# A change to a kernel

A Trainium2 kernel in raw Bass. Each change is traced through the code before it is run; then its result is given, and at the end why.

## The inputs

From the reference program:

~~~python
D_MODEL = 1024
BATCH = 1
SEQ = 512
DEPTH = 2
N_MIXERS = 2
N_META = 16
EXPAND = 2
E_POOL = EXPAND * D_MODEL
POOL_WINDOWS = (2, 4, 8, 16)
N_POOL_GROUPS = len(POOL_WINDOWS)
POOL_GROUP_DIM = E_POOL // N_POOL_GROUPS
E_HGRN = EXPAND * D_MODEL
HGRN_HEAD_DIM = 128
N_HGRN_HEADS = E_HGRN // HGRN_HEAD_DIM
CHUNK = 64
PAD_FRONT = (-N_META) % CHUNK
N_POOL_LAYERS = (DEPTH + 1) // 2
N_HGRN_LAYERS = DEPTH // 2
EPS = 1e-6
N_Q_HEADS = 8
N_KV_HEADS = 2
HEAD_DIM = 64
ATTN_WIDTH = N_Q_HEADS * HEAD_DIM
KV_WIDTH = N_KV_HEADS * HEAD_DIM
WINDOW = 128
ATTN_BLOCK = 128
GMLP_GROUPS = 4
GMLP_GROUP_DIM = 128
GMLP_WIDTH = GMLP_GROUPS * GMLP_GROUP_DIM
CHUNK_2 = 128
SPLITS = (ATTN_WIDTH, KV_WIDTH, KV_WIDTH, ATTN_WIDTH,
          GMLP_WIDTH, GMLP_WIDTH, GMLP_WIDTH, D_MODEL, D_MODEL)
IN_WIDTH = sum(SPLITS)
ALPHA = (2 * DEPTH) ** 0.25
BETA = (8 * DEPTH) ** -0.25
LN_EPS = 1e-5
_drawn_inputs = setup_inputs
def setup_inputs(seed=0):
    out = dict(first_inputs(seed))
    for name, value in second_inputs(seed + 1).items():
        if name != "x":
            out[name + "_2"] = value
    return out
def setup_inputs(seed=0):
    import zlib
    import numpy as np
    out = dict(_drawn_inputs(seed))
    spreads = {}
    factors = {'b_in_2': 8.0,
     'attn_sinks_2': 200.0,
     'gmlp_ln_g_2': 53.878,
     'gmlp_ln_b_2': 50.789,
     'w_spatial_2': 3.029,
     'b_spatial_2': 53.983,
     'b_out_2': 2.807,
     'w_branch_attn_2': 4.01}
    for name, (base, spread) in spreads.items():
        noise = np.random.default_rng([zlib.crc32(name.encode()), seed]).standard_normal(out[name].shape)
        drawn = base * np.exp(spread * noise) if base else spread * noise
        out[name] = __import__('jax').numpy.asarray(drawn.astype(out[name].dtype))
    for name, factor in factors.items():
        out[name] = (out[name] * factor).astype(out[name].dtype)
    return out
~~~

## The kernel

This version passes the check below. Parts that the changes do not touch are left out, as marked.

~~~python
from contextlib import ExitStack
import concourse.bass as bass
from concourse import mybir
F32 = mybir.dt.float32
F32R = mybir.dt.float32r
I32 = mybir.dt.int32
ALU = mybir.AluOpType
ACT = mybir.ActivationFunctionType
AX_X = mybir.AxisListType.X
P = 128
D = 1024
KT = D // P
# ... lines 13 to 21 left out
CH = SEQ // P
# ... lines 23 to 27 left out
DEPTH = 2
# ... lines 29 to 32 left out
ALPHA = (2 * DEPTH) ** 0.25
# ... lines 34 to 37 left out
COL2 = {"q": 0, "k": 4, "v": 5, "za": 6, "u": 10, "vg": 14, "zg": 18, "ga": 22, "gg": 30}
# ... lines 39 to 41 left out
def plan_a():
    units = []
    for gg in range(2):
        m = 14 * gg
        units += [(gg, "v", n, "k8", m + n, 0) for n in range(4)]
        units += [(gg, "gate", n, "k8", m + 4 + n, 0) for n in range(4)]
        units += [(gg, "grp", n, "k4", m + 8 + n // 2, n % 2) for n in range(4)]
        units += [(gg, "out", n, "k4", m + 10 + n // 2, n % 2) for n in range(8)]
    return units
def plan_c():
    units, m, u = [], 0, 0
    def add(stage, first, count, kind):
# ... lines 54 to 59 left out
    for stage, count in (("q", 4), ("k", 1), ("v", 1), ("za", 4), ("u", 4)):
        add(stage, 0, count, "k8")
    add("vg", 0, 1, "vg")
    add("zg", 0, 4, "k8")
    for half in range(2):
        add("ga", 4 * half, 4, "k8")
        add("gg", 4 * half, 4, "k8")
        add("bra", 4 * half, 4, "k4")
        add("brg", 4 * half, 4, "k4")
# ... lines 69 to 71 left out
WO_PIECES = 8
C_PIECES, C_UNITS = WO_PIECE + WO_PIECES, WO_UNIT + 2
A_ITERS, A_PIECES, A_UNITS = 2, 28, len(A_PLAN)
PAIR_UNITS = [("f", 0), ("f", 1), ("q", 0), ("q", 1), ("i", 0), ("i", 1), ("g", 0), ("g", 1)]
OUT_UNITS = 8
WARM = 14
PAD_B, PAD_C = 32, 16
LAST = 256
WO_LIN = WO_UNIT + 2
C_STEPS = WO_LIN + WO_PIECES
PA, UA = 0, 0
PB, UB = PA + A_ITERS * A_PIECES, UA + A_ITERS * A_UNITS
B_PIECES, B_STEPS = 20, 24
PC, UC = PB + NG * B_PIECES, UB + NG * B_STEPS
U7, P7 = UB + 8 + 24 * (NG - 2) + 16, PB + 8 + 20 * (NG - 2) + 16
PO2, PO3 = P7 + 8, P7 + 12
# ... lines 88 to 90 left out
def program(nc, a, out):
    with ExitStack() as ctx:
        def sb(name, shape, dt=F32, where=ctx):
            return where.enter_context(nc.sbuf_tensor(name, shape, dt))
        def sem(name):
            return ctx.enter_context(nc.semaphore(name))
# ... lines 97 to 127 left out
        qbias = sb("qbias", [P, DEPTH * 4])
        with ExitStack() as in_a:
            with ExitStack() as opening:
                xt = sb("xt", [P, CH, D], where=opening)
                mt = sb("mt", [META, D], where=opening)
# ... lines 133 to 135 left out
                msq = sb("msq", [META, D], where=opening)
# ... lines 137 to 192 left out
        xr = sb("xr", [P, CH, D], where=in_c)
        with ExitStack() as before_c:
            fnw = sb("fnw", [P, D], where=before_c)
# ... lines 196 to 204 left out
        lnst = sb("lnst", [P, CH, 16], where=in_c)
        sb("y_place", [P, PAD_C], where=in_c)
        with ExitStack() as before_g:
            ws = sb("ws", [P, 4, P], where=before_g)
            qs_b = sb("qs_b", [P, 4, SEQ], F32R, where=before_g)
            with ExitStack() as in_rows:
                brow = sb("brow", [P, D], where=in_rows)
# ... lines 212 to 239 left out
        lng = sqs[:, :, :].rearrange("p s t -> p (s t)")[:, 0:D]
        lnb = xns[:, :, :].rearrange("p s t -> p (s t)")[:, 0:D]
        junk = sqs[:, :, :].rearrange("p s t -> p (s t)")[:, 0:D]
# ... lines 243 to 290 left out
        ao_full = sem("ao_full")
# ... lines 292 to 298 left out
        hrow_ready = sem("hrow_ready")
        brow_landed, res_ready = sem("brow_landed"), sem("res_ready")
        y0_full, y1_full, y0_even, y1_ready = sem("y0_full"), sem("y1_full"), sem("y0_even"), sem("y1_ready")
        ss_ready, ln_ready, std_ready = sem("ss_ready"), sem("ln_ready"), sem("std_ready")
        bn_ready, mu_ready, xg_ready = sem("bn_ready"), sem("mu_ready"), sem("xg_ready")
        x_ready, xt_full, xthi_ready, xtlo_ready = (sem("x_ready"), sem("xt_full"), sem("xthi_ready"),
                                                    sem("xtlo_ready"))
        gb_landed, out_sent = sem("gb_landed"), sem("out_sent")
        passed = {"sp": sem("passed_sp"), "pool": sem("passed_pool"), "dve": sem("passed_dve")}
        def wait_apart(eng, name, *waits):
            for s, v in waits:
                eng.wait_ge(s, v)
            eng.sem_inc(passed[name], 1)
        def raw_view(kind, m):
            slot, q = raw[(m // 2) % RAW], m % 2
            if kind == "vg":
# ... lines 315 to 324 left out
        def split_lo(dve, kind, m, before):
            dve.wait_ge(hi_ready, before + m + 1)
            dve.tensor_tensor(piece(wlo, kind, m), raw_view(kind, m), piece(whi, kind, m),
                              ALU.subtract).then_inc(lo_ready, 1)
# ... lines 329 to 332 left out
        def unit(pe, slot, kind, m, half, K, rhs, tokens, k_wait=None, mid=None, late=None):
            hi, lo = piece(whi, kind, m), piece(wlo, kind, m)
            cols = slice(128 * half, 128 * half + 128)
            parts = [(0, 0 if rhs is of_xc else META, SEQ)] if tokens == SEQ else [(0, 0, TH), (1, TH, TH)]
            for n, (bank, t0, w) in enumerate(parts):
                for k in range(K):
                    if n == 0 and k_wait is not None:
                        k_wait(k)
                    mm = products(pe, acc[slot][:, bank, 0:w], (hi[:, k, cols], lo[:, k, cols]),
# ... lines 342 to 358 left out
        def weighted_lo(dve, v, k, wcol):
            dve.wait_ge(xhi_ready, 8 * v + k + 1)
            dve.scalar_tensor_tensor(out=xlo[:, k, :], in0=h[:, k, :], scalar=vec1[:, wcol + k:wcol + k + 1],
                                     in1=xhi[:, k, :], op0=ALU.mult, op1=ALU.subtract).then_inc(xlo_ready, 1)
# ... lines 363 to 365 left out
        def inverse_vector(dve):
            dve.wait_ge(sq_used, 1)
            dve.tensor_scalar(halves(rstd[:, :]), aux[:, :, 0:TH], EPS, None, ALU.add).then_inc(ms_ready, 1)
# ... lines 369 to 411 left out
        def mask_of(level):
# ... lines 413 to 415 left out
            cols = masks[:, P + 64 * (level - 1):P + 64 * level].rearrange("p (b m) -> p b m", m=m)
            return cols[:, None, :, :].to_broadcast([P, CH, 64 // m, m])
        o_turn = nc.dram_tensor("o_turn", (P, 2, SEQ), F32).ap()
        v_turn = nc.dram_tensor("v_turn", (P, 2, SEQ + 32), F32).ap()
# ... lines 420 to 426 left out
        def first_products(pe, par, x):
            l0 = first_at(par, x)
            both = qall[x][:, l0:l0 + 2, :]
            for c, n in [(c, n) for c in range(CH) for n in range(4)]:
                rows = slice(32 * n, 32 * n + 32)
# ... lines 432 to 435 left out
        def level_products(pe, level, par, x):
# ... lines 437 to 439 left out
            for s0, t0, row, col in unmasked(level):
                mm = pe.matmul(dst_of[row:row + 32, col:col + m],
                               k[:, META + s0:META + s0 + 32], q[:, t0:t0 + m], start=True, stop=True)
            for c, n in [(c, n) for c in range(CH) for n in range(4)] if level <= MASKED else []:
                rows = slice(32 * n, 32 * n + 32)
# ... lines 445 to 521 left out
        def b_vector_step(dve, s, pair, par, z=(zhib, zlob)):
            def scores_read(level, x):
# ... lines 524 to 537 left out
                elif level > MASKED:
                    for n in range(64 // m):
                        rows = slice(2 * m * n, 2 * m * n + m)
# ... lines 541 to 581 left out
            elif s == S_KV:
                for x in range(2):
# ... lines 584 to 589 left out
                    for c in range(CH - 1):
                        dve.wait_ge(st_ready, 8 * pair + 4 * x + c + 1)
                        dve.scalar_tensor_tensor(out=st[x][:, c + 1, :], in0=st[x][:, c, :],
                                                 scalar=tb[x][128][:, c:c + 1],
                                                 in1=aux2[:, x, P * (c + 1):P * (c + 2)],
                                                 op0=ALU.mult, op1=ALU.add).then_inc(st_ready, 1)
            elif s == S_O:
                dve.wait_ge(o2_ready, 2 * pair + 2)
                dve.tensor_scalar(om[:, 8:16], om[:, 0:8], 1.0 / P, EPS, ALU.mult, ALU.add)\
# ... lines 599 to 601 left out
            elif s == S_ON:
# ... lines 603 to 618 left out
                for x in range(2):
                    dve.wait_ge(zbhi_ready, 2 * pair + x + 1)
                    at = 2 * par + x
                    dve.tensor_tensor(z[1][:, at, :], og[x][:, :], z[0][:, at, :], ALU.subtract)\
# ... lines 623 to 676 left out
            if part == "first":
                return UB // 2
            if part == "last":
                return U7 // 2
            return UB // 2 + (4 if part == "odd" else 8) + (B_STEPS // 2) * i
        def c_base(i):
            return LC + C_STEPS * i
        ATT = [(p, b) for p in range(4) for b in range(CH)]
        VALUES_AT = {10: 0, 14: 1, 17: 2, 19: 3}
        BACK_AT = {4: 0, 6: 1, 10: 2, 11: 3, 14: 4, 15: 5, 17: 6, 18: 7}
        p_turn = nc.dram_tensor("p_turn", (32, len(ATT), 4, SEQ), F32).ap()
        STEP_OF = {}
        FREED = {}
        n_steps = 0
        for entry in C_PLAN:
            stage, index, kind, m, half, u = entry
            if kind == "vg":
                for q in range(4):
# ... lines 695 to 699 left out
            STEP_OF[stage, index] = n_steps
# ... lines 701 to 704 left out
        for stage, index, kind, m, half, u in C_PLAN:
# ... lines 706 to 709 left out
        def c_slots():
            att = 0
            order = []
            for entry in C_PLAN:
                stage, index, kind, m, half, u = entry
                for q in range(4 if kind == "vg" else 1):
                    side = []
                    if stage == "za" and index == 0:
                        pass
                    elif att < len(ATT) and stage in ("za", "u", "vg", "zg", "ga", "gg"):
# ... lines 720 to 723 left out
                    elif att <= max(VALUES_AT) and att >= len(ATT):
                        side.append(("att", att))
                        att += 1
                    if stage in ("gg",) and index < 4:
                        side.append(("mix", index))
# ... lines 729 to 737 left out
        def load_chunk(sp, n, slot, src, kind, value):
            if not isinstance(value, int) or value > 0:
                wait_apart(sp, "sp", (lo_ready, value))
            w = 256 if kind == "k8" else 512
            sp.dma_start(raw[slot][:, :].rearrange("p (k n) -> p k n", n=w), src)\
# ... lines 743 to 753 left out
        def _(sp):
            def const(dst, src):
                sp.dma_start(dst, src).then_inc(const_landed, 16)
            def x_part(rows, cols, landed):
                sp.dma_start(xt[:, rows.start // P:rows.stop // P, cols],
                             a["x"][0][rows, cols].rearrange("(c p) n -> p c n", p=P)).then_inc(landed, 16)
            def first_chunk(k0, k1, landed):
                sp.dma_start(raw[0][:, 256 * k0:256 * k1].rearrange("p (k n) -> p k n", n=256),
                             w_in_a[:, k0:k1, 0:256]).then_inc(landed, 16)
            x_part(slice(2 * P, SEQ), slice(0, 2 * P), x_landed[0])
            sp.dma_start(ident[:, :], a["c_ident"]).then_inc(first_landed, 16)
            sp.dma_start(rows1[NW0:FNW, :], a["norm_w"].rearrange("l (k p) -> (l k) p", p=P))\
              .then_inc(first_landed, 16)
            first_chunk(2, 4, first_half)
            x_part(slice(2 * P, SEQ), slice(2 * P, 4 * P), x_landed[1])
            first_chunk(4, KT, raw_landed[0])
            for n in (2, 3):
                x_part(slice(0, SEQ), slice(2 * P * n, 2 * P * n + 2 * P), x_landed[n])
# ... lines 772 to 777 left out
            for i in range(A_ITERS):
                n = 0
                for gg in range(2):
                    g = 2 * i + gg
# ... lines 782 to 785 left out
                    for kind, src in srcs:
# ... lines 787 to 789 left out
                        if g == 0 and n == 1:
                            sp.wait_ge(x_landed[3], 16)
                        load_chunk(sp, n, n % 2, src, kind, PA + A_PIECES * i + 2 * n - 2 + CREDIT)
                        n += 1
            def load_pair(i, part):
                pair, _, before = pair_units(i, part)
                for n, col in enumerate((E, 0, 2 * E, 3 * E)):
                    load_and_turn(sp, n, n % 2, w_in_b[:, :, bass.ds(col + 256 * pair, 256)], "k8",
                               before + 2 * n - 2 + CREDIT)
            def load_out_b(g, before):
                for n in range(2):
                    load_and_turn(sp, n, n % 2, w_out_b[:, bass.ds(GT * g, GT), 512 * n:512 * n + 512], "k4",
                               before + 2 * n - 2 + CREDIT)
            def values_in(pair):
                sp.wait_ge(vb_sent, 16 * pair + 16)
                if pair:
                    sp.wait_ge(o_full, 2 * pair)
                cols = v_turn.rearrange("(a p) x t -> p x a t", a=4)
                for b in range(4):
                    sp.dma_start(vts[32 * b:32 * b + 32, :, :, :], cols[:, :, :, P * b:P * b + P])\
                      .then_inc(vt_landed, 16)
                sp.dma_start(vtms[0:META, :, :].rearrange("p x (a j) -> p x a j", a=4), cols[0:META, :, :, SEQ:SEQ + 32])\
# ... lines 812 to 824 left out
            def load_and_turn(sp, n, slot, src, kind, value):
                nonlocal loaded
                load_chunk(sp, n, slot, src, kind, value)
# ... lines 828 to 831 left out
            for what, i, part in steps:
# ... lines 833 to 836 left out
                if part == "first":
                    sp.wait_ge(xlo_ready, 16)
                    sp.dma_start(masks[:, :], a["c_masks"]).then_inc(mask_landed, 16)
            for g in (NG - 2, NG - 1):
                for n in range(2):
                    load_and_turn(sp, n, n % 2, w_out_b[:, GT * g:GT * (g + 1), 512 * n:512 * n + 512], "vg",
                                  (PO2 if g == NG - 2 else PO3) + 2 * n - 2 + CREDIT)
            sp.wait_ge(zblo_ready, 4 * NG - 2)
            sp.dma_start(fnw[:, :], a["final_norm_w"].rearrange("(o n) -> o n", o=1).to_broadcast([P, D]))\
              .then_inc(fnw_landed, 16)
            for i in range(DEPTH):
                chunks = []
                for stage, index, kind, m, half, u in C_PLAN:
# ... lines 850 to 855 left out
                    elif kind == "k4":
                        src = w_bra if stage == "bra" else w_brg
                        chunks.append((kind, src[:, 4 * i:4 * i + 4, P * index:P * index + 512]))
                    else:
                        col = P * (COL2[stage] + index)
# ... lines 861 to 864 left out
                for n, (kind, src) in enumerate(chunks):
                    N = C_PIECES // 2 * i + n
                    if n == len(chunks) - 2:
                        sp.wait_ge(yalo_ready, 4 * i + 4)
                        sp.wait_ge(yglo_ready, 4 * i + 4)
                        sp.dma_start(lng, a["ln_g_2"][i:i + 1, :].to_broadcast([P, D])).then_inc(gb_landed, 16)
                        sp.dma_start(lnb, a["ln_b_2"][i:i + 1, :].to_broadcast([P, D])).then_inc(gb_landed, 16)
                    load_chunk(sp, N, N % 2, src, kind, PC + 2 * N - 2 + CREDIT)
            for c in range(CH - 1):
                sp.wait_ge(x_ready, 4 * DEPTH + c + 1)
                sp.dma_start(out[0][P * c:P * c + P, :], xr[:, c, :]).then_inc(out_sent, 16)
            for half in range(2):
                cols = slice(512 * half, 512 * half + 512)
                sp.wait_ge(x_ready, 4 * DEPTH + CH + half)
                sp.dma_start(out[0][P * (CH - 1):P * CH, cols], xr[:, CH - 1, cols]).then_inc(out_sent, 16)
            sp.wait_ge(out_sent, 16 * (CH + 1))
        @block.gpsimd
        def _(pool):
            pool.memset(ones_d[:, :], 1.0 / D).then_inc(ones_ready, 1)
            pool.memset(ss[:, :, :], 0.0).then_inc(ss_zero, 1)
            for buf in vpad + spad:
                pool.memset(buf[:, 0:META], 0.0).then_inc(pads_ready, 1)
            for k in range(1, KT):
# ... lines 888 to 890 left out
                pool.tensor_tensor(xn[0], sq[0] if k == 1 else xn[0], sq[k % 2], ALU.add).then_inc(sq_summed, 1)
# ... lines 892 to 925 left out
                            pool.wait_ge(k_step, k_after(pair, 2 * g + 1, x))
                            k_times(2 * g + 2, x)
            pool.wait_ge(x_ready, 4)
            pool.dma_start(nd[:, :], a["c_nd"]).then_inc(c_landed, 16)
            pool.dma_start(causal[:, :], a["c_causal"]).then_inc(c_landed, 16)
            for i in range(DEPTH):
                for m in range(PIECES, WO_PIECE):
                    split_lo(pool, C_KIND[m], C_PIECES * i + m, PC)
        @block.tensor
        def _(pe):
            pe.wait_ge(ones_ready, 1)
            for n in range(WARM):
                pe.matmul(aux[:, n % 2, 0:P], ones_d[:, :], ones_d[:, :], start=True, stop=True)
            def idle(n):
                for _ in range(n):
                    pe.matmul(acc[1][:, 1, 0:P], ones_d[:, :], ones_d[:, :], start=True, stop=True)
# ... lines 942 to 1025 left out
            def out_a_pair(i, G, u, m):
                pe.wait_ge(lo_ready, PA + A_PIECES * i + m + 1 + CREDIT)
                hi, lo = piece(whi, "k4", m), piece(wlo, "k4", m)
                for n, tiles in ((0, (0, 1, 2)), (1, (0,)), (0, (3,)), (1, (1, 2, 3))):
                    if tiles[0] == 0:
                        pe.wait_ge(acc_done[(u + n) % 2], UA // 2 + (A_UNITS // 2) * i + (u + n) // 2)
                    cols = slice(P * n, P * n + P)
                    for half in range(2):
                        for k in tiles:
# ... lines 1035 to 1037 left out
                            mm = products(pe, acc[(u + n) % 2][:, half, 0:TH], (hi[:, k, cols], lo[:, k, cols]),
# ... lines 1039 to 1041 left out
            for i in range(A_ITERS):
                for u, (gg, stage, n, kind, m, half) in enumerate(A_PLAN):
                    G = 2 * i + gg
# ... lines 1045 to 1149 left out
            def turn(b, c):
                pe.wait_ge(x_ready, 4 * b + c + 1)
# ... lines 1152 to 1168 left out
            pe.wait_ge(x_ready, 2)
# ... lines 1170 to 1173 left out
            def att_tensor(i, s):
                base = 16 * i
                for t in range(4 * VALUES_AT[s], 4 * VALUES_AT[s] + 4) if s in VALUES_AT else ():
# ... lines 1177 to 1188 left out
                    mm.then_inc(ao_full, 1)
# ... lines 1190 to 1226 left out
            def q_part(i, u, half):
                M = C_PIECES * i + u
                hi, lo = piece(whi, "k8", M), piece(wlo, "k8", M)
                if half == 0 and u < 2:
                    pe.wait_ge(acc_done[u], c_done(i, u) - 1)
                    pe.wait_ge(x_ready, 4 * i + 2)
# ... lines 1233 to 1300 left out
            for i in range(DEPTH):
# ... lines 1302 to 1306 left out
                for (stage, index, kind, m, half, u), q, side in C_ORDER:
# ... lines 1308 to 1323 left out
                    else:
                        k_wait = None
                        if stage in ("bra", "brg"):
                            y, ready = ((yah, yal), yalo_ready) if stage == "bra" else ((ygh, ygl), yglo_ready)
                            rhs = lambda k, t0, w: (y[0][:, k, :], y[1][:, k, :])
                            if index == 0:
                                k_wait = lambda k: pe.wait_ge(ready, 4 * i + k + 1)
# ... lines 1331 to 1339 left out
        def _(act):
# ... lines 1341 to 1348 left out
            def row_squares(half, tiles):
                cols = slice(4 * P * half, 4 * P * half + 4 * P)
# ... lines 1351 to 1394 left out
            act.activation(sv[:, 2, :], sv[:, 1, :], ACT.Sqrt, scale=float(D * D)).then_inc(sx_root, 1)
# ... lines 1396 to 1528 left out
            for s in range(STEPS):
# ... lines 1530 to 1533 left out
                if s in (1, 2):
                    c = 1 + s
                    act.wait_ge(ht_full, c - 1)
                    act.activation(xr[:, c, :].rearrange("p (j n) -> p j n", j=2), acc[c % 2][:, :, :],
# ... lines 1538 to 1556 left out
            def deviation(b, c):
                act.wait_ge(ln_ready, 8 * b + 2 * c + 2)
                act.activation(lnst[:, c, 15:16], lnst[:, c, 15:16], ACT.Sqrt).then_inc(std_ready, 1)
            def squares(c):
# ... lines 1561 to 1563 left out
                else:
                    act.wait_ge(hrow_ready, c - 1)
                    src, dst = xr[:, c, :], junk
                act.activation(dst, src, ACT.Square, accum_out=lnst[:, c, 12:13]).then_inc(ss_ready, 1)
# ... lines 1568 to 1582 left out
            def att_scalar(i, s, between=None):
# ... lines 1584 to 1590 left out
                if s in BACK_AT:
# ... lines 1592 to 1596 left out
                    if base + t >= 4:
                        act.wait_ge(ao_full, base + 4 * (t // 4))
# ... lines 1599 to 1610 left out
                if s in VALUES_AT:
                    p = VALUES_AT[s]
                    act.wait_ge(ya_ready, 1 + 4 * i + p + 1)
                    act.activation(yah[:, p, :], sq[0][:, 0:SEQ], ACT.Copy).then_inc(yahi_ready, 1)
            for i in range(DEPTH):
# ... lines 1616 to 1618 left out
                act.dma_start(brow[:, :], a["b_out_2"][i:i + 1, :].to_broadcast([P, D])).then_inc(brow_landed, 16)
                def rows(dst, src):
                    act.dma_start(dst, src).then_inc(lc_landed, 16)
                def row(name, w):
# ... lines 1623 to 1626 left out
                rows(gvg[:, :], row("gmlp_ln_g_2", 512))
                rows(bevg[:, :], row("gmlp_ln_b_2", 512))
                rows(bsp[:, :, :].rearrange("p g t -> p (g t)"),
                     a["b_spatial_2"].rearrange("l g t -> l (g t)")[i:i + 1, :].to_broadcast([P, 512]))
                rows(sinks[:, :], row("attn_sinks_2", 8))
                for (stage, index, kind, m, half, u), q, side in C_ORDER:
                    slot, n = u % 2, index % 4
                    psum = acc[slot][:, u // 2 if stage == "q" else 0, :]
                    b = bias(COL2[stage] + index) if stage in COL2 else None
                    step = STEP_OF[stage, index] - (3 - q if stage == "vg" else 0)
                    if stage not in ("bra", "brg"):
                        act.wait_ge(lin_done, c_base(i) + step)
                    if stage == "q":
# ... lines 1640 to 1644 left out
                        for x in range(2):
                            own = slice(HD * x, HD * x + HD)
# ... lines 1647 to 1654 left out
                                    act.activation(kch[kv][HD * x:HD * x + HD, :],
                                                   kf[HD * kv:HD * kv + HD, :], ACT.Copy).then_inc(kc_high, 1)
                    elif stage in ("za", "zg"):
                        act.activation(sgc[slot][:, :], psum, ACT.Sigmoid, bias=b).then_inc(sigc_ready, 1)
                    elif stage == "u":
                        act.activation(ug[:, n, :], psum, ACT.Gelu, bias=b).then_inc(acc_done[slot], 1)
                    elif stage in ("ga", "gg"):
                        if index == 4:
                            act.wait_ge(mlo_ready, 8 * i + 4)
                        act.activation((gac if stage == "ga" else ggc)[:, n, :], psum, ACT.Sigmoid, bias=b)\
                           .then_inc(acc_done[slot], 1)
                    def vn_gelu():
                        for c in range(CH):
                            if c % 2 == 0:
                                act.wait_ge(vgb_ready, 2 * i + c // 2 + 1)
                            else:
                                act.wait_ge(acc_done[c // 2], c_done(i, u + c // 2))
                            act.activation(vn[:, c, :], vn[:, c, :], ACT.Gelu).then_inc(vgg_ready, 1)
# ... lines 1673 to 1685 left out
                    if stage == "brg":
                        act.wait_ge(m_ready, 8 * i + index + 1)
                        act.activation(mhi[:, index, :], gac[:, n, :], ACT.Copy).then_inc(mhi_ready, 1)
# ... lines 1689 to 1695 left out
                if i < DEPTH - 1:
# ... lines 1697 to 1713 left out
        def _(dve):
# ... lines 1715 to 1728 left out
            def x_low(k):
                dve.wait_ge(xhi_ready, k + 1)
                dve.scalar_tensor_tensor(out=xlo[:, k, META:T], in0=x_turned(k),
                                         scalar=vec1[:, NW0 + k:NW0 + k + 1], in1=xhi[:, k, META:T],
                                         op0=ALU.mult, op1=ALU.subtract).then_inc(xlo_ready, 1)
            def half_lo(m):
                dve.wait_ge(half_high, m + 1)
                dve.tensor_tensor(piece(wlo, "k8", m)[:, 0:4, :], raw_view("k8", m)[:, 0:4, :],
                                  piece(whi, "k8", m)[:, 0:4, :], ALU.subtract).then_inc(half_low, 1)
            def rest_lo(m):
                dve.wait_ge(hi_ready, m + 1)
                dve.tensor_tensor(piece(wlo, "k8", m)[:, 4:KT, :], raw_view("k8", m)[:, 4:KT, :],
                                  piece(whi, "k8", m)[:, 4:KT, :], ALU.subtract).then_inc(lo_ready, 1)
            x_low(0)
            dve.wait_ge(meta_high, 1)
            dve.tensor_tensor(xlo[:, :, 0:META], meta_w, xhi[:, :, 0:META], ALU.subtract).then_inc(meta_high, 1)
# ... lines 1745 to 1766 left out
            dve.tensor_reduce(sv[:, 0, :], ss[:, :, :], AX_X, ALU.add).then_inc(sx_step, 1)
            dve.wait_ge(sx_step, 1)
            dve.tensor_scalar(sv[:, 1, :], sv[:, 0, :], 1.0 / D, EPS, ALU.mult, ALU.add).then_inc(sx_step, 1)
# ... lines 1770 to 1778 left out
            def bounds_first():
                dve.wait_ge(vec_ready, 3)
                for l in range(DEPTH):
# ... lines 1782 to 1786 left out
                dve.tensor_tensor(lbt[:, 1, :], l0, lbt[:, 0, :], ALU.subtract).then_inc(lb_step, 1)
                dve.tensor_tensor(lbt[:, 2, :], l1, lbt[:, 0, :], ALU.subtract).then_inc(lb_step, 1)
            def bounds_last():
                dve.wait_ge(lb_exp, 1)
                dve.tensor_tensor(lbt[:, 5, :], lbt[:, 3, :], lbt[:, 4, :], ALU.add).then_inc(lb_step, 1)
# ... lines 1792 to 1797 left out
                dve.tensor_tensor(lbt[:, 2, :], lbt[:, 0, :], lbt[:, 1, :], ALU.add).then_inc(lb_step, 1)
                dve.wait_ge(lb_step, 8)
                dve.tensor_tensor(lb[:, :], lbt[:, 2, :], lbt[:, 0, :], ALU.subtract).then_inc(lb_step, 1)
                dve.wait_ge(lb_step, 9)
                dve.tensor_scalar(oml[:, :], lb[:, :], -1.0, 1.0, ALU.mult, ALU.add).then_inc(lb_step, 1)
            def u_lo(G, n):
                dve.wait_ge(uhi_ready, 4 * G + n + 1)
                dve.tensor_tensor(ulo[:, n, :], pu[n % 2][:, :], uhi[:, n, :], ALU.subtract)\
# ... lines 1806 to 1816 left out
            for i in range(A_ITERS):
                for u, (gg, stage, n, kind, m, half) in enumerate(A_PLAN):
                    G, slot = 2 * i + gg, u % 2
# ... lines 1820 to 1822 left out
                    if stage == "v":
# ... lines 1824 to 1838 left out
                        dve.tensor_tensor(shifted(spad[0], 0), shifted(v, 1), shifted(v, 0), ALU.add)\
                           .then_inc(win_step, 1)
                        for j in range(G):
                            dve.wait_ge(win_step, 1 + w0 + j + 1)
                            src, dst = spad[j % 2], spad[1 - j % 2]
                            dve.tensor_tensor(shifted(dst, 0), shifted(src, 2 << j), shifted(src, 0), ALU.add)\
# ... lines 1845 to 1852 left out
                        dve.scalar_tensor_tensor(out=pu[slot][:, :], in0=shifted(window, 0), scalar=0.5 ** (G + 1),
                                                 in1=shifted(v, 0), op0=ALU.mult, op1=ALU.subtract)\
# ... lines 1855 to 1896 left out
            def b_pair(i, part, process, after, hold=False):
# ... lines 1898 to 1909 left out
                def finish(j):
                    what, x = PAIR_UNITS[j]
                    col = bass.ds(2 * pair + x, 1)
                    if what == "f":
                        dve.wait_ge(sgb_ready, 6 * pair + x + 1)
                        dve.tensor_scalar(fb[par][x][:, :], sgb[x][:, :], oml[:, col], lb[:, col],
                                          ALU.mult, ALU.add).then_inc(f_ready, 1)
# ... lines 1917 to 1962 left out
            def split_lo_at(p0, m, kind):
                dve.wait_ge(hi_ready, p0 + m + 1)
                dve.tensor_tensor(piece(wlo, kind, m), raw_view(kind, m), piece(whi, kind, m),
                                  ALU.subtract).then_inc(lo_ready, 1)
            def b_out(u0, p0, ahead, held):
                for n in range(OUT_UNITS):
                    dve.wait_ge(lin_done, u0 + n + 1)
                    dve.tensor_tensor(h[:, n, META:T], acc[n % 2][:, 0, :], h[:, n, META:T], ALU.add)\
# ... lines 1971 to 1988 left out
            def last_norm_vector():
                pair = 2 * NG - 1
                for x in range(2):
                    r = slice(CH * x, CH * x + CH)
                    dve.wait_ge(o2_ready, 2 * pair + x + 1)
                    dve.tensor_scalar(om[:, 8:16][:, r], om[:, 0:8][:, r], 1.0 / P, EPS, ALU.mult, ALU.add)\
# ... lines 1995 to 2015 left out
            def turned_lo(b, c):
                dve.wait_ge(xthi_ready, 4 * b + c + 1)
                src = aux2
                dve.tensor_tensor(xcl[:, :, P * c:P * c + P],
                                  src[:, :, :].rearrange("p j (k t) -> p (j k) t", t=P),
                                  xch[:, :, P * c:P * c + P], ALU.subtract).then_inc(xtlo_ready, 1)
            def h_row(c):
# ... lines 2023 to 2028 left out
                row = xr[:, c, :].rearrange("p (j n) -> p j n", j=2)
                dve.tensor_tensor(row, src[:, :, :], row, ALU.add).then_inc(hrow_ready, 1)
            def root_of(b, c, src, *scale):
                dve.tensor_scalar(lnst[:, c, 14:15], src, *scale).then_inc(ln_ready, 1)
                dve.wait_ge(ln_ready, 8 * b + 2 * c + 1)
                dve.reciprocal(lnst[:, c, 15:16], lnst[:, c, 14:15]).then_inc(ln_ready, 1)
            def rms_row(c):
                dve.wait_ge(ss_ready, c + 1)
                root_of(0, c, lnst[:, c, 12:13], 1.0 / D, EPS, ALU.mult, ALU.add)
                dve.wait_ge(std_ready, c + 1)
                if c == 0:
                    dve.wait_ge(fnw_landed, 16)
                row = xr[:, c, :].rearrange("p (j n) -> p j n", j=2)
                dve.scalar_tensor_tensor(out=row, in0=acc[c][:, :, :] if c < 2 else row,
                                         scalar=lnst[:, c, 15:16],
                                         in1=fnw[:, :].rearrange("p (j n) -> p j n", j=2),
                                         op0=ALU.mult, op1=ALU.mult).then_inc(x_ready, 1)
# ... lines 2046 to 2060 left out
            def y_first(i, c):
# ... lines 2062 to 2066 left out
                row = xr[:, c, 0:512]
                dve.tensor_tensor(row, acc[c // 2][:, c % 2, :], row, ALU.add)\
# ... lines 2069 to 2071 left out
                last = i == DEPTH - 1 and c == CH - 1
                dve.bn_stats(last_st[:, 0:6] if last else lnst[:, c, 0:6], row).then_inc(bn_ready, 1)
            def y_last(i, c):
                row = xr[:, c, 512:1024]
                for n, (src, cols) in enumerate(((aux[:, 1, 0:LAST], slice(0, LAST)),
                                                 (aux2[:, 0, 0:512 - LAST], slice(LAST, 512)))):
# ... lines 2078 to 2081 left out
                    dve.tensor_tensor(row[:, cols], src, row[:, cols], ALU.add).then_inc(y1_ready, 1)
                    dve.wait_ge(y1_ready, 4 * i + c + 1 + n)
                    dve.bn_stats(last_st[:, 6 + 6 * n:12 + 6 * n], row[:, cols]).then_inc(bn_ready, 1)
                dve.wait_ge(bn_ready, 8 * i + 4 + c + 2)
                dve.bn_aggr(lnst[:, c, 12:14], last_st).then_inc(mu_ready, 1)
            def y_second(i, c, held=False):
                if i == DEPTH - 1 and c == CH - 1:
                    y_last(i, c)
                else:
                    y_row(i, c)
                dve.wait_ge(mu_ready, 4 * i + c + 1)
                root_of(i + 1, c, lnst[:, c, 13:14], LN_EPS, None, ALU.add)
                if c == 0:
                    dve.wait_ge(gb_landed, 32 * i + 32)
                if i == DEPTH - 1 and c == CH - 1:
                    for half in range(2):
                        cols = slice(512 * half, 512 * half + 512)
                        dve.scalar_tensor_tensor(out=xr[:, c, cols], in0=xr[:, c, cols], scalar=lnst[:, c, 12:13],
                                                 in1=lng[:, cols], op0=ALU.subtract, op1=ALU.mult)\
                           .then_inc(xg_ready, 1)
                        dve.wait_ge(xg_ready, 4 * i + c + 1 + half)
                        if half == 0:
                            dve.wait_ge(std_ready, 4 * i + 4 + c + 1)
                        dve.scalar_tensor_tensor(out=xr[:, c, cols], in0=xr[:, c, cols], scalar=lnst[:, c, 15:16],
                                                 in1=lnb[:, cols], op0=ALU.mult, op1=ALU.add).then_inc(x_ready, 1)
                    return
                dve.scalar_tensor_tensor(out=xr[:, c, :], in0=xr[:, c, :], scalar=lnst[:, c, 12:13], in1=lng,
                                         op0=ALU.subtract, op1=ALU.mult).then_inc(xg_ready, 1)
                if not held:
                    y_scaled(i, c)
            def y_row(i, c):
                if c < CH - 1:
                    dve.wait_ge(y1_full, 3 * i + c + 1)
                else:
                    dve.wait_ge(lin_done, c_base(i + 1))
                row = xr[:, c, 512:1024]
                dve.tensor_tensor(row, aux[:, c % 2, :], row, ALU.add).then_inc(y1_ready, 1)
                dve.wait_ge(y1_ready, 4 * i + c + 1)
                dve.bn_stats(lnst[:, c, 6:12], row).then_inc(bn_ready, 1)
                dve.wait_ge(bn_ready, 8 * i + 4 + c + 1)
                dve.bn_aggr(lnst[:, c, 12:14], lnst[:, c, 0:12]).then_inc(mu_ready, 1)
            def y_scaled(i, c):
                dve.wait_ge(xg_ready, 4 * i + c + 1)
                dve.wait_ge(std_ready, 4 * i + 4 + c + 1)
                dve.scalar_tensor_tensor(out=xr[:, c, :], in0=xr[:, c, :], scalar=lnst[:, c, 15:16], in1=lnb,
                                         op0=ALU.mult, op1=ALU.add).then_inc(x_ready, 1)
            def residual(i, c):
                if c == 0:
                    dve.wait_ge(brow_landed, 16 * i + 16)
                dve.scalar_tensor_tensor(out=xr[:, c, :], in0=xr[:, c, :], scalar=ALPHA, in1=brow[:, :],
                                         op0=ALU.mult, op1=ALU.add).then_inc(res_ready, 1)
            def q_low(i, n):
                for x in range(2):
                    own, other = slice(HD * x, HD * x + HD), slice(HD * (1 - x), HD * (1 - x) + HD)
                    head = qs[2 * n + x]
                    dve.wait_ge(qs_high, 8 * i + 2 * n + x + 1)
                    dve.tensor_tensor(head[other, :], qf[n % 2][own, :], head[own, :], ALU.subtract)\
                       .then_inc(qs_low, 1)
            def k_low(i):
                dve.wait_ge(kc_high, 4 * i + 4)
                for kv in range(2):
                    own = slice(HD * kv, HD * kv + HD)
                    for x in range(2):
                        dve.tensor_tensor(kcl[kv][HD * x:HD * x + HD, :], kf[own, :], kch[kv][own, :],
                                          ALU.subtract).then_inc(kc_low, 1)
            def att_vector(i, s):
# ... lines 2148 to 2157 left out
                if s < len(ATT):
# ... lines 2159 to 2167 left out
                    for x in range(2):
                        dve.scalar_tensor_tensor(out=sc[z][:, x, lo:2 * P], in0=nd[:, lo:], scalar=SLOPES[2 * p + x],
                                                 in1=aux[:, x, lo:2 * P],
                                                 op0=ALU.mult, op1=ALU.add).then_inc(asc_ready, 1)
# ... lines 2172 to 2185 left out
            def att_gate(i, s):
                if s in VALUES_AT:
                    p = VALUES_AT[s]
                    dve.wait_ge(ao_full, 16 * i + 4 * p + 4)
# ... lines 2190 to 2194 left out
            def att_vector_out(i, s):
                if s in VALUES_AT:
                    p = VALUES_AT[s]
                    dve.wait_ge(yahi_ready, 4 * i + p + 1)
                    dve.tensor_tensor(yal[:, p, :], sq[0][:, 0:SEQ], yah[:, p, :], ALU.subtract)\
                       .then_inc(yalo_ready, 1)
            def mix_vector(i, g):
                y, w0 = xn[g % 2][:, 0:SEQ], 12 * i + 3 * g
                dve.wait_ge(mix_full, 4 * i + g + 1)
                dve.tensor_tensor(y.rearrange("p (c t) -> p c t", c=CH),
                                  aux[:, 1, :].rearrange("p (c t) -> p c t", c=CH),
                                  bsp[:, g:g + 1, :].to_broadcast([P, CH, P]), ALU.add).then_inc(yg_step, 1)
# ... lines 2207 to 2211 left out
                dve.tensor_tensor(ygl[:, g, :], y, ygh[:, g, :], ALU.subtract).then_inc(yglo_ready, 1)
# ... lines 2213 to 2217 left out
            def vg_root(i):
# ... lines 2219 to 2223 left out
                dve.tensor_scalar(vgr[:, :], vgst[:, :, 7], LN_EPS, None, ALU.add).then_inc(vgn, 1)
                dve.wait_ge(vgn, w0 + 9)
                dve.reciprocal(vgr[:, :], vgr[:, :]).then_inc(vgn, 1)
            def vg_affine(i, c):
# ... lines 2228 to 2230 left out
                dve.scalar_tensor_tensor(out=v, in0=v, scalar=vgst[:, c, 6:7], in1=gvg[:, :],
                                         op0=ALU.subtract, op1=ALU.mult).then_inc(vgn, 1)
                dve.wait_ge(vgn, 14 * i + 10 + c + 1)
                dve.scalar_tensor_tensor(out=v, in0=v, scalar=vgr[:, c:c + 1], in1=bevg[:, :],
                                         op0=ALU.mult, op1=ALU.add).then_inc(vn_step, 1)
            def merged_low(i, index):
                dve.wait_ge(mhi_ready, 8 * i + index + 1)
                dve.tensor_tensor(mlo[:, index, :], gac[:, index % 4, :], mhi[:, index, :], ALU.subtract)\
# ... lines 2239 to 2244 left out
            for i in range(DEPTH):
                for (stage, index, kind, m, half, u), q, side in C_ORDER:
                    slot, n = u % 2, index % 4
                    psum = acc[slot][:, 0, :]
                    step = c_base(i) + STEP_OF[stage, index]
                    if stage in ("za", "zg"):
                        dve.wait_ge(sigc_ready, 8 * i + (4 if stage == "zg" else 0) + n + 1)
                        dve.scalar_tensor_tensor(out=(za if stage == "za" else zg)[:, n, :], in0=psum,
                                                 scalar=vec2[:, NIN2 * i + COL2[stage] + n:NIN2 * i + COL2[stage] + n + 1],
                                                 in1=sgc[slot][:, :], op0=ALU.add, op1=ALU.mult)\
                           .then_inc(acc_done[slot], 1)
                    elif stage == "vg" and q == 3:
                        dve.wait_ge(lin_done, step)
                        dve.wait_ge(lc_landed, 96 * i + 96)
                        for c in range(CH):
                            dve.tensor_tensor(vn[:, c, :], acc[c // 2][:, c % 2, :], bvg[:, :], ALU.add)\
# ... lines 2261 to 2264 left out
                    elif stage == "ga" and index == 4:
                        merged_low(i, 3)
                    elif stage == "brg":
# ... lines 2268 to 2270 left out
                        dve.tensor_tensor(gac[:, n, :], gac[:, n, :], ggc[:, n, :], ALU.add)\
# ... lines 2272 to 2283 left out
                    if stage == "ga" and index in (1, 2, 3):
                        for c in ((0,), (1, 2), (3,))[index - 1]:
# ... lines 2286 to 2365 left out
    for name, value in [(n, inputs[n]) for n in _INS] + list(shape_constants(np).items()):
# ... lines 2367 to 2373 left out
~~~

## The check

Each version is built for the chip and then run in the instruction-level simulator with its race detector on. The run must end, and the outputs must be finite and agree with the reference within bounds. A version can fail by a data race, a semaphore race, a deadlock, NaN or inf, wrong values, a read of memory that it has not written, or a refusal by the build. The simulator fills memory that was never written with NaN and refuses most reads of bytes that still belong to an earlier tile. The race detector takes semaphore waits and drains, with what follows from them, as order. Queue order serves between TensorE's matmuls and transposes, except in the row-tile case below; on another engine it does not order a compute instruction's write after an earlier compute instruction's read, whatever the distance. It also counts as data races, when nothing orders them, two engines on one PSUM bank and 32-partition quadrant, reads included; two matmuls from different row tiles of one tiling mode into one bank and quadrant; and two Pool instructions in which different Q7 cores both read or both write the same 16 partitions, the cores being counted from each operand's start partition. A wait on an engine's compute instruction covers its earlier compute instructions. Most reads of SBUF or PSUM bytes last written under another tensor's name are refused, padding included.

## Change 1, to the kernel above

~~~diff
--- before.py
+++ after.py
@@ -77,6 +77,7 @@
 WARM = 14
 PAD_B, PAD_C = 32, 16
 LAST = 256
+OWN = 704
 WO_LIN = WO_UNIT + 2
 C_STEPS = WO_LIN + WO_PIECES
 PA, UA = 0, 0
@@ -304,6 +305,7 @@
         x_ready, xt_full, xthi_ready, xtlo_ready = (sem("x_ready"), sem("xt_full"), sem("xthi_ready"),
                                                     sem("xtlo_ready"))
         gb_landed, out_sent = sem("gb_landed"), sem("out_sent")
+        rest_ready = sem("rest_ready")
         passed = {"sp": sem("passed_sp"), "pool": sem("passed_pool"), "dve": sem("passed_dve")}
         def wait_apart(eng, name, *waits):
             for s, v in waits:
@@ -873,9 +875,8 @@
             for c in range(CH - 1):
                 sp.wait_ge(x_ready, 4 * DEPTH + c + 1)
                 sp.dma_start(out[0][P * c:P * c + P, :], xr[:, c, :]).then_inc(out_sent, 16)
-            for half in range(2):
-                cols = slice(512 * half, 512 * half + 512)
-                sp.wait_ge(x_ready, 4 * DEPTH + CH + half)
+            for ready, value, cols in ((rest_ready, 2, slice(OWN, D)), (x_ready, 4 * DEPTH + CH, slice(0, OWN))):
+                sp.wait_ge(ready, value)
                 sp.dma_start(out[0][P * (CH - 1):P * CH, cols], xr[:, CH - 1, cols]).then_inc(out_sent, 16)
             sp.wait_ge(out_sent, 16 * (CH + 1))
         @block.gpsimd
@@ -931,6 +932,15 @@
             for i in range(DEPTH):
                 for m in range(PIECES, WO_PIECE):
                     split_lo(pool, C_KIND[m], C_PIECES * i + m, PC)
+            row, c = xr[:, CH - 1, OWN:D], CH - 1
+            pool.wait_ge(gb_landed, 32 * DEPTH)
+            pool.wait_ge(mu_ready, 4 * DEPTH)
+            pool.scalar_tensor_tensor(out=row, in0=row, scalar=lnst[:, c, 12:13], in1=lng[:, OWN:D],
+                                      op0=ALU.subtract, op1=ALU.mult).then_inc(rest_ready, 1)
+            pool.wait_ge(rest_ready, 1)
+            pool.wait_ge(std_ready, 4 * DEPTH + CH)
+            pool.scalar_tensor_tensor(out=row, in0=row, scalar=lnst[:, c, 15:16], in1=lnb[:, OWN:D],
+                                      op0=ALU.mult, op1=ALU.add).then_inc(rest_ready, 1)
         @block.tensor
         def _(pe):
             pe.wait_ge(ones_ready, 1)
@@ -2094,16 +2104,13 @@
                 if c == 0:
                     dve.wait_ge(gb_landed, 32 * i + 32)
                 if i == DEPTH - 1 and c == CH - 1:
-                    for half in range(2):
-                        cols = slice(512 * half, 512 * half + 512)
-                        dve.scalar_tensor_tensor(out=xr[:, c, cols], in0=xr[:, c, cols], scalar=lnst[:, c, 12:13],
-                                                 in1=lng[:, cols], op0=ALU.subtract, op1=ALU.mult)\
-                           .then_inc(xg_ready, 1)
-                        dve.wait_ge(xg_ready, 4 * i + c + 1 + half)
-                        if half == 0:
-                            dve.wait_ge(std_ready, 4 * i + 4 + c + 1)
-                        dve.scalar_tensor_tensor(out=xr[:, c, cols], in0=xr[:, c, cols], scalar=lnst[:, c, 15:16],
-                                                 in1=lnb[:, cols], op0=ALU.mult, op1=ALU.add).then_inc(x_ready, 1)
+                    dve.scalar_tensor_tensor(out=xr[:, c, 0:OWN], in0=xr[:, c, 0:OWN], scalar=lnst[:, c, 12:13],
+                                             in1=lng[:, 0:OWN], op0=ALU.subtract, op1=ALU.mult)\
+                       .then_inc(xg_ready, 1)
+                    dve.wait_ge(xg_ready, 4 * i + c + 1)
+                    dve.wait_ge(std_ready, 4 * i + 4 + c + 1)
+                    dve.scalar_tensor_tensor(out=xr[:, c, 0:OWN], in0=xr[:, c, 0:OWN], scalar=lnst[:, c, 15:16],
+                                             in1=lnb[:, 0:OWN], op0=ALU.mult, op1=ALU.add).then_inc(x_ready, 1)
                     return
                 dve.scalar_tensor_tensor(out=xr[:, c, :], in0=xr[:, c, :], scalar=lnst[:, c, 12:13], in1=lng,
                                          op0=ALU.subtract, op1=ALU.mult).then_inc(xg_ready, 1)
~~~

### Trace

1. The hunks in order.
 - Constant `OWN = 704` is added.
 - Semaphore `rest_ready` is added.
 - SP: the two final half-row DMAs become `xr[:, 3, 704:1024]` behind `rest_ready` 2 and `xr[:, 3, 0:704]` behind `x_ready` 12.
 - Pool: two `scalar_tensor_tensor` on `xr[:, 3, 704:1024]` are appended. They wait on `gb_landed` 64, `mu_ready` 8, `rest_ready` 1 and `std_ready` 12, and read `lnst[:, 3, 12]`, `lnst[:, 3, 15]`, `lng` and `lnb`.
 - DVE: in `y_second` at i=1, c=3, the two-trip loop becomes one pair on columns 0:704.

2. Semaphore `x_ready`. The increments are four from `rms_row` (0 to 4), four at i=0 (to 8), then c=0..2 at i=1 (to 11). The special case used to give two (12, 13) and now gives one (12). SP waits 9, 10 and 11 for c=0..2, then `4 * DEPTH + CH` = 12. The old wait at 13 (`CH + half` with half=1) is removed with the loop. The printed PE waits `4 * b + c + 1` concern the inputs of layers 0 and 1, at most 8. No printed wait asks for 13.

3. Semaphore `xg_ready`. Before, the last case incremented to 8 and 9 with waits 8 and 9. Now there is one increment, to 8, and `dve.wait_ge(xg_ready, 4 * i + c + 1)` = 8. The earlier seven come from DVE for (0,0..3) and (1,0..2), whether `held` or not, because the increment precedes the `if not held`. The count of 8 therefore needs the new first instruction itself to finish, which orders the in-place read after the write.

4. Does Pool read `xr[:, 3, 704:1024]` only after DVE's last add? `y_last` writes 512:768 and 768:1024 (LAST = 256), each with `then_inc(y1_ready, 1)`, then runs `bn_stats` over each. It waits `bn_ready` at 8+4+3+2 = 17, and `bn_aggr` increments `mu_ready`. Increments of `mu_ready` come one per (i, c), so the eighth is this `bn_aggr`. Pool's `wait_ge(mu_ready, 4 * DEPTH)` = 8 therefore covers both adds, both `bn_stats` reads and the write of `lnst[:, 3, 12:14]`. Column 704 falls inside the first piece, 512:768, and that piece is covered as well. Earlier readers of the row, such as PE's turn at b=1, had to be ordered before DVE's rewrite of the row (`residual`, then the adds). Pool comes after those DVE writes, so it inherits that order.

5. Does a DVE instruction after `bn_aggr` touch Pool's bytes? `root_of(2, 3, lnst[:, c, 13:14], ...)` reads column 13 and writes 14, then the reciprocal writes 15. ACT's `deviation` rewrites 15 in place. Pool's first instruction reads column 12 only, so it shares no byte with them. Pool's second reads column 15. `std_ready` gets one per `deviation(b, c)`, and b=0..2 gives 12. `wait_ge(std_ready, 4 * DEPTH + CH)` = 12 is met only after the last square root, which itself waits `ln_ready` at 8*2+2*3+2 = 24, so it follows the reciprocal. DVE's new pair writes 0:704 and Pool's 704:1024; these are byte ranges 0:2816 and 2816:4096 of the row, disjoint.

6. `lng` and `lnb`. They are views of `sqs` and `xns`, filled by SP with 16 each per layer. Two layers give 64 in all, so Pool's 64 means all four DMAs have landed in full; the Trainium skill's DMA page says only the full count proves that, and here no further DMA can fill it. The layer-1 DMA writes `sqs` under its own name through the view, and Pool reads through the same view, so the name matches. ACT's `junk` view also lies on `sqs`. Its printed use is in `squares`, tied to `hrow_ready`, the b=0 norm. Is there a possible late writer? DVE reads the same `lng` in `y_second` over the same period, and SP issues no later load into it. Lines between are left out; nothing printed writes it late.

7. Pool's own order. The first instruction writes the row, and `pool.wait_ge(rest_ready, 1)` stands before the second. The Trainium skill's GPSIMD page warns that consecutive Pool instructions are no barrier between Q7 cores, and this wait is the remedy it names. Both start at partition 0 over 128 partitions, so each core keeps its own 16. The previous Pool work, `split_lo`, writes `wlo`, not this row.

8. Could Pool block something? The additions sit after the last `split_lo` of i=1, and nothing printed follows in the Pool block. `mu_ready` 8 needs DVE's final rows, which need PE's output products; those depend on earlier Pool splits, already issued. After `mu_ready` 8, `std_ready` 12 needs ACT and DVE only. No engine but SP waits on `rest_ready`. SP waits 2 there first, then 12 on `x_ready`, and neither depends on SP's DMAs at that point. The gb DMAs were issued long before. No cycle forms.

9. Output and final count. SP issues three full rows plus two pieces, five DMAs, 80 = `16 * (CH + 1)`. The ranges 704:1024 and 0:704 cover the row exactly once. `rest_ready` 2 needs both Pool increments, so the DMA follows the second write. DVE's `x_ready` 12 follows its second write.

10. Arithmetic. Pool computes (x - mean) * g and then (result * rstd) + b, the same formula as DVE, in fp32. The per-partition scalars are `[P, 1]` and the columns of `lng` and `lnb` match `OWN:D`.

11. Legality. `xr`, `lnst`, `lng` and `lnb` are SBUF, so Pool's ban on PSUM is not touched. All operands are F32. `row` and `c` become locals of the Pool function, bound just before use; a left-out earlier use of the same names cannot be ruled out. Does the builder accept `scalar_tensor_tensor` with a pointer scalar on Pool? The Trainium skill does not say for this opcode; it states elementwise `tensor_tensor` works there. This stays an uncertainty. One extra semaphore is small against the 256 on the core, of which some are reserved, but the full total is not printed.

12. Weighing. Every wait value matches the count of its increments, and each moved access has an order. The riskiest new access is Pool's read and rewrite of `xr[:, 3, 704:1024]` after DVE's adds and statistics, closed by `pool.wait_ge(mu_ready, 4 * DEPTH)`. The remaining risk is a refusal of the Pool opcode, which no printed line supports. The forecast is a pass.

Verdict before the run: it passes the check (chance of passing: 80 in 100).

### Result

The version was refused by the build.

~~~text
ValueError: I-939: Engine Pool is invalid for TensorScalarPtr instruction. Must be DVE. A scalar_tensor_tensor runs only on the Vector engine (DVE), and the compiler refuses the program. Use nc.vector.scalar_tensor_tensor
  line 2378, in kernel: program(nc, args, out)
  line 882, in program: @block.gpsimd
  line 938, in _: pool.scalar_tensor_tensor(out=row, in0=row, scalar=lnst[:, c, 12:13], in1=lng[:, OWN:D],
~~~

## Trying a fix

The build stops at line 938, the first appended `pool.scalar_tensor_tensor`: its TensorScalarPtr instruction must be on DVE, and the engine given is Pool. Step 11 left exactly this question open. The second appended call has the same form and would be refused next. No semaphore count or address enters the refusal. A repair has to keep columns 704:1024 on Pool and use operations that Pool accepts. The kernel already builds `pool.tensor_tensor` with `ALU.add`, and `split_lo(pool, ...)` with `ALU.subtract`. Each fused call therefore becomes two `tensor_tensor` calls, with the `[P, 1]` statistic broadcast along the free axis. Moving the calls to `dve` would build but undo the split. Four in-place steps need three waits between them, and SP must wait for `rest_ready` 4 instead of 2.

~~~diff
--- before.py
+++ after.py
@@ -876,5 +876,5 @@
                 sp.wait_ge(x_ready, 4 * DEPTH + c + 1)
                 sp.dma_start(out[0][P * c:P * c + P, :], xr[:, c, :]).then_inc(out_sent, 16)
-            for ready, value, cols in ((rest_ready, 2, slice(OWN, D)), (x_ready, 4 * DEPTH + CH, slice(0, OWN))):
+            for ready, value, cols in ((rest_ready, 4, slice(OWN, D)), (x_ready, 4 * DEPTH + CH, slice(0, OWN))):
                 sp.wait_ge(ready, value)
                 sp.dma_start(out[0][P * (CH - 1):P * CH, cols], xr[:, CH - 1, cols]).then_inc(out_sent, 16)
@@ -936,10 +936,14 @@
             pool.wait_ge(gb_landed, 32 * DEPTH)
             pool.wait_ge(mu_ready, 4 * DEPTH)
-            pool.scalar_tensor_tensor(out=row, in0=row, scalar=lnst[:, c, 12:13], in1=lng[:, OWN:D],
-                                      op0=ALU.subtract, op1=ALU.mult).then_inc(rest_ready, 1)
+            mean = lnst[:, c, 12:13].to_broadcast([P, D - OWN])
+            rest_std = lnst[:, c, 15:16].to_broadcast([P, D - OWN])
+            pool.tensor_tensor(row, row, mean, ALU.subtract).then_inc(rest_ready, 1)
             pool.wait_ge(rest_ready, 1)
+            pool.tensor_tensor(row, row, lng[:, OWN:D], ALU.mult).then_inc(rest_ready, 1)
+            pool.wait_ge(rest_ready, 2)
             pool.wait_ge(std_ready, 4 * DEPTH + CH)
-            pool.scalar_tensor_tensor(out=row, in0=row, scalar=lnst[:, c, 15:16], in1=lnb[:, OWN:D],
-                                      op0=ALU.mult, op1=ALU.add).then_inc(rest_ready, 1)
+            pool.tensor_tensor(row, row, rest_std, ALU.mult).then_inc(rest_ready, 1)
+            pool.wait_ge(rest_ready, 3)
+            pool.tensor_tensor(row, row, lnb[:, OWN:D], ALU.add).then_inc(rest_ready, 1)
         @block.tensor
         def _(pe):
~~~

Both refused calls are gone, and the four replacements use an instruction that Pool already runs here. `rest_ready` counts 1 to 4; waits at 1, 2 and 3 order the in-place steps, and SP waits for 4. The formula is unchanged and no buffer is added. The new risk is the broadcast of a `[P, 1]` view along its last axis; a race through a left-out access, hidden by the refusal, is a smaller one. A pass is likely. Chance of passing: 85 in 100.

The patched version passed the check.

The run confirms that the refused call was the fault, and that Pool accepts `tensor_tensor` with `ALU.mult` and with a `[P, 1]` view broadcast along the last axis; the patched version was not run on a chip. The patch cures the fault and keeps columns 704:1024 on Pool. It gives up the fused form: four Pool instructions in place of two, with two more waits on `rest_ready`. The build had refused only the first of the two calls, not both; it stopped before the second, to which the rule in its message applies as well. No other printed Pool call needs mending.

## Why change 1 failed

The deciding rule comes from the build's message: a `scalar_tensor_tensor` runs only on DVE. The check falls while the `@block.gpsimd` function is being traced, before any semaphore or byte range matters. Before the change, both steps on the last row were `dve.scalar_tensor_tensor` calls, so the rule was kept.

On a chip. The build refuses this version, so no program exists and nothing reaches a chip.

The trace in hindsight. Step 11 asked the right question, whether Pool accepts `scalar_tensor_tensor`, but left it as "an uncertainty" beside the remark that `tensor_tensor` works there. Step 12 then discounted a refusal because "no printed line supports" it. What is known of one instruction on Pool does not settle the other.

The printed code gave a warning, though not a proof. Every printed `scalar_tensor_tensor` of the passing kernel is a `dve.` call, while the printed Pool compute calls are `pool.memset` and `pool.tensor_tensor`, apart from the helpers `split_lo`, which is also a `tensor_tensor`, and `k_times`, whose body is left out. The added call was the first of its kind on Pool in the printed lines, and the most exposed place in the change.

Step 11 also said "All operands are F32", but the declarations of `sqs` and `xns`, beneath `lng` and `lnb`, are not printed. Step 8 said that no engine but SP waits on `rest_ready`; Pool does too, in its own `pool.wait_ge(rest_ready, 1)`, as step 7 says. That slip has no part in the refusal. The counts in steps 2 to 5 and 9 hold. The patched version raises only the count of `rest_ready`, from 2 to 4, and its pass found no race in the split of the row between the two engines.

To carry over. When a change moves work to another engine, check each instruction kind on that engine before tracing semaphores: on Pool, `tensor_tensor` being accepted says nothing of `scalar_tensor_tensor`, which the build allows only on DVE.
